# A change to a kernel

A Trainium2 kernel in raw Bass. Each change is traced through the code before it is run; then its result is given, and at the end why.

## The inputs

From the reference program:

~~~python
D_MODEL = 1024
BATCH = 1
SEQ = 128
DEPTH = 2
DEC_BATCH = 1
DEC_SEQ = 512
PAST_LEN = 128
GRID_W = 64
HEAD_DIM = 64
H_NA = 6
H_DN = 4
H_DF = 6
W_NA = H_NA * HEAD_DIM
W_DN = H_DN * HEAD_DIM
W_DF = H_DF * HEAD_DIM
DF_QK = HEAD_DIM // 2
WIN_R = 8
WIN_C = 16
QCB = 16
KCB = 32
CONV_K = 5
CHUNK = 64
Q_BLOCK = 128
D_FF = 2816
N_EXPERTS = 8
TOP_K = 2
MOE_FF = 1408
N_DENSE = (DEPTH + 1) // 2
N_MOE = DEPTH // 2
ALPHA = (2 * DEPTH) ** 0.25
BETA_INIT = (8 * DEPTH) ** -0.25
LN_EPS = 1e-5
RMS_EPS = 1e-6
ROPE_BASE = 10000.0
NEG_INF = -1e30
PROJ_SIZES = (W_NA, W_NA, W_NA, 3 * W_DN, W_DN, 2 * H_DN, 2 * H_DN, W_DF, W_DF, W_DF)
P_IN = 3 * W_NA + 4 * W_DN + 4 * H_DN + 3 * W_DF
kernel_name = 'hybrid_natten_deltanet_diffattn_step'
~~~

The reference program's inputs, by name, type and shape:

~~~text
x_prompt: float32 [1, 128, 1024]
x_sample: float32 [1, 512, 1024]
cache_na_k: float32 [1, 2, 128, 6, 64]
cache_na_v: float32 [1, 2, 128, 6, 64]
cache_df_k: float32 [1, 2, 128, 6, 64]
cache_df_v: float32 [1, 2, 128, 6, 64]
state_dn: float32 [1, 2, 2, 4, 64, 64]
c: float32 [1, 1024]
c_ctx: float32 [1024]
ada_w: float32 [2, 1024, 6144]
ada_b: float32 [2, 6144]
w_in: float32 [2, 1024, 3344]
conv_dn: float32 [2, 5, 768]
a_log_dn: float32 [2, 2, 4]
dt_bias_dn: float32 [2, 2, 4]
onorm_dn: float32 [2, 64]
rpb_na: float32 [2, 6, 15, 31]
lambda_df: float32 [2, 4, 32]
subln_df: float32 [2, 64]
w_out: float32 [2, 1024, 1024]
ln1_g: float32 [2, 1024]
ln1_b: float32 [2, 1024]
ln2_g: float32 [2, 1024]
ln2_b: float32 [2, 1024]
ffn_w_gate: float32 [1, 1024, 2816]
ffn_w_up: float32 [1, 1024, 2816]
ffn_w_down: float32 [1, 2816, 1024]
router_w: float32 [1, 1024, 8]
router_b: float32 [1, 8]
moe_w_gate: float32 [1, 8, 1024, 1408]
moe_w_up: float32 [1, 8, 1024, 1408]
moe_w_down: float32 [1, 8, 1408, 1024]
~~~

## The kernel

This version passes the check below. Parts that the changes do not touch are left out, as marked.

~~~python
import math
from contextlib import ExitStack
import numpy as np
import concourse.bass as bass
from concourse import mybir
ALU = mybir.AluOpType
ACT = mybir.ActivationFunctionType
F32 = mybir.dt.float32
U32 = mybir.dt.uint32
F32R = mybir.dt.float32r
AX = mybir.AxisListType
P = 128
D = 1024
KD = D // P
TILES = 5
TOK = TILES * P
HALF = TOK // 2
DEPTH = 2
HD = 64
H_NA, H_DN, H_DF = 6, 4, 6
W_NA, W_DN, W_DF = H_NA * HD, H_DN * HD, H_DF * HD
DFQ = HD // 2
GRID_W, ROWS = 64, 8
WIN_R, WIN_C = 8, 16
CONV_K = 5
# ... lines 26 to 34 left out
M_SLOTS, M_HI = 8, 4
# ... lines 36 to 38 left out
LN_EPS, RMS_EPS = 1e-5, 1e-6
NEG = -1e30
BANK = 512
KEPT = 11460
ADA_LOADS = 6 * D // P // 2
ADA_FIRST = ADA_LOADS // 3
ADA_UNIT = 4
FEAT_TILES = 18
FEAT_LOADS = FEAT_TILES // 2
TOKM_LOADS = 4
OUT_LOADS = 4
TOKM_ORDER = (TOKM_LOADS, *range(TOKM_LOADS))
NORM_CUTS = (0, BANK, 2 * BANK, 2 * TOK)
FIRST_FEAT = ADA_FIRST
FIRST_TOKM = FIRST_FEAT + FEAT_LOADS
SECOND_ADA = FIRST_TOKM + TOKM_LOADS
FIRST_OUT = SECOND_ADA + ADA_LOADS - ADA_FIRST
LOADS = FIRST_OUT + OUT_LOADS
RING = 4
RING_W = 2 * KD * P
# ... lines 59 to 68 left out
NLEV = 7
# ... lines 70 to 74 left out
PR_SUB, PR_ON = 0, HD
PR_ALOG, PR_DTB = 2 * HD, 2 * HD + 8
PR_LAM = PR_DTB + 8
PR_RB = PR_LAM + 4 * DFQ
PR_CONV = PR_RB + EXPERTS
PR_SC = PR_CONV + 6 * CONV_K
PR_RW = PR_SC + 4
PR_WAB = PR_RW + KD * EXPERTS
# ... lines 83 to 88 stand in the diff
NEAR_AT = [min(max(QCB * b - WIN_C // 2, 0), GRID_W - KCB) for b in range(NEAR_BLOCKS)]
SHIFTS = sorted({QCB * b - at for b, at in enumerate(NEAR_AT)})
NEAR_KEYS = ROWS * KCB
NEAR_W = NEAR_KEYS + P
# ... lines 93 to 99 stand in the diff
    i, j = np.arange(P)[:, None], np.arange(P)[None, :]
    c[:, C_ID:C_ID + P] = i == j
# ... lines 102 to 139 left out
        first = np.clip(q - WIN_C // 2, 0, GRID_W - WIN_C)
# ... lines 141 to 145 left out
        self.eng, self.sem, self.n = eng, sem, 0
# ... lines 147 to 154 left out
def build(nc, x_in, cond_in, ada_bias_in, const_in, par_in, ln_in, ada_in, feat_in, tokm_in, out_in,
          unit_in, down_in, moe_gu_in, moe_down_in, zero_in, ctx_na_k, ctx_na_v, ctx_df_k, ctx_df_v, state_in, table_in,
          y_prompt, y_sample, new_na_k, new_na_v, new_df_k, new_df_v, new_state):
    with ExitStack() as ctx:
# ... lines 159 to 165 left out
        psum = ctx.enter_context(nc.psum_tensor("psum", [P, 8 * BANK], F32))
# ... lines 167 to 172 left out
        def parts(region, *sizes):
            out, at = [], 0
            for n in sizes:
                out.append(region[:, at:at + n])
                at += n
            assert at <= region.shape[1], (at, region.shape)
            return out
        def bank(b, lo=0, hi=BANK):
            return psum[:, b * BANK + lo:b * BANK + hi]
        def heads(ap, n, w=HD):
            return ap.rearrange("p (h d) -> p h d", h=n)
        keep = take(C_KEEP)
        ident, upper, lower, ones, blocks = (keep[:, i * P:(i + 1) * P] for i in range(5))
        iota8 = take(EXPERTS)
        X = take(TILES * D)
        xt = [X[:, t * D:(t + 1) * D] for t in range(TILES)]
        par = take(PR_ALL)
        cond = take(2 * KD)
        mod = take(2 * 6 * KD)
# ... lines 192 to 195 left out
        RL = take(4 * D)
        ring = twin("ring", RING * RING_W)
        slot = [ring[:, s * RING_W:(s + 1) * RING_W] for s in range(RING)]
        HTO = twin("input", KD * TOK)
        HT = HTO.rearrange("p (k t) -> p k t", k=KD)
        O = HTO.rearrange("p (t d) -> p t d", t=TILES)
        R12 = twin("stage", FEAT_TILES * TOK + TILES * VT_W + 11700)
        R1 = R12[:, 0:FEAT_TILES * TOK + TILES * VT_W]
        FT = R1[:, 0:FEAT_TILES * TOK].rearrange("p (i t) -> p i t", i=FEAT_TILES)
        VT = R1[:, FEAT_TILES * TOK:].rearrange("p (t d) -> p t d", t=TILES)
        OT = R1[:, 0:KD * TOK].rearrange("p (k t) -> p k t", k=KD)
        OT_HI = R1[:, KD * TOK:2 * KD * TOK].rearrange("p (k t) -> p k t", k=KD)
# ... lines 208 to 218 left out
        def high(ap):
            return r32(ap).bitcast(F32)
        def r32(ap):
            return bass.AP(twins[ap.tensor.name], ap.offset, ap.ap)
        g_row = [RL[:, 0:D], RL[:, D:2 * D]]
# ... lines 224 to 241 left out
        norms = [r[:, j * TOK:(j + 1) * TOK] for r in (norm_q, norm_k) for j in range(2)]
        ab_hi, ab_lo = parts(ab_both, KD * 16, KD * 16)
        rot = RL[:, 4 * D - BANK:4 * D]
        conv_y = RL[:, 0:2 * TOK]
        perm, cosT, sinT = parts(rope_c, P, 512, 512)
        proj_hi = [R2[:, i * RING_W:(i + 1) * RING_W] for i in range(2)]
# ... lines 248 to 256 stand in the diff
        (z, zr, za, sp, gg, beta, eg, tl, cd, egb) = parts(misc, *[TILES * 8] * 10)
        gct, alog, lamw, lam, mv, rstd, subw, ssq, lampr, wts = parts(
            misc[:, 400:], 80, 8, 2, 1, 10, 5, HD, 50, DFQ, 15)
        nb, sm, rc, cc = (r.rearrange("p (s c) -> p s c", s=SLOTS) for r in parts(misc[:, 80:160], *[6 * SLOTS] * 3, 3 * SLOTS))
        lg, top, idx = parts(misc, *[TILES * EXPERTS] * 3)
        tmp_o, st_x = parts(bPT, 512, 24 * TILES)
# ... lines 263 to 266 left out
        M_HIGH = [m_hi[:, i * RING_W:(i + 1) * RING_W] for i in range(M_HI)]
        M_SLOT = slot + [m_more[:, i * RING_W:(i + 1) * RING_W] for i in range(M_SLOTS - RING)]
# ... lines 269 to 281 left out
        def sem(name):
            return ctx.enter_context(nc.semaphore(name))
# ... lines 284 to 295 left out
        s_ctx_na = sem("ctx_na_keys_in")
        s_ctx_df = sem("ctx_df_keys_in")
        s_ctx_nv = sem("ctx_na_values_in")
        s_ctx_dv = sem("ctx_df_values_in")
        s_kv_out = sem("kv_out")
        s_st_out = sem("state_out")
        ring_used = sem("ring_used")
# ... lines 303 to 308 left out
        s_ss = sem("square_sums")
# ... lines 310 to 313 left out
        s_score = sem("scores")
        s_first = sem("second_map_begun")
        s_pt = sem("probs_turned")
        s_pv = sem("values_mixed")
        s_ot = sem("outputs_turned")
        s_o = sem("out_projected")
        s_gb = sem("gate_rows")
# ... lines 321 to 359 left out
        a_rstd = sem("act_rstd")
        v_var = sem("vec_variances")
# ... lines 362 to 367 left out
        a_ot = sem("act_outputs_high")
        a_oh = sem("act_out_weights_high")
        a_gb = sem("act_gate_rows")
# ... lines 371 to 377 left out
        a_lam = sem("act_lambda")
# ... lines 379 to 389 left out
        v_dn = [sem(f"vec_dn{d}") for d in range(2)]
        v_dec = sem("vec_dn_differences")
        v_st = [sem(f"vec_state{d}") for d in range(2)]
        v_nb = sem("vec_negmax")
# ... lines 394 to 400 stand in the diff
        v_hid = sem("vec_hidden")
        v_acc = sem("vec_unit_added")
# ... lines 403 to 412 left out
        g_ol = sem("pool_out_weights_low")
# ... lines 414 to 418 left out
        def place(l, i):
            return LOADS * l + UNIT_LOADS * units_before(l) + i
        def unit_place(l, u, f):
            return LOADS * (l + 1) + UNIT_LOADS * (units_before(l) + u) + f
        def fixed_slot(i):
            return (i + 3) % RING
        def fixed_landed(l, i):
            s = fixed_slot(i)
            return s_ring[s], 16 * (FIXED_IN_SLOT[s] * l + UNIT_IN_SLOT[s] * units_before(l) + i // RING + 1)
# ... lines 428 to 432 left out
        CREDIT = 3
# ... lines 434 to 448 left out
        NORMS = TILES + 2
        tile_end = [max(n for n, j in enumerate(UNITS) if j[1] == t) for t in range(TILES)]
        N_UNITS = len(UNITS)
# ... lines 452 to 471 left out
        for n, (a, b) in enumerate(dn_units[1:], 1):
            for d, t in ((0, a), (1, b)):
                first_touch[(t, d)] = (d == 0 and n < TILES - t) or (d == 1 and n < t)
# ... lines 475 to 494 stand in the diff
            kind, x = UNITS[u][0], scores_of(u)
            if kind == "prompt near":
                return x[:, 0:3 * P].rearrange("p (n k) -> p n k", n=3)
            if kind == "prompt diff":
                return x[:, 0:2 * BANK].rearrange("p (i k) -> p i k", i=2)[:, :, 0:3 * P].rearrange("p i (n k) -> p i n k", n=3)
            if kind == "near":
# ... lines 501 to 503 left out
        def feature_moves(i, b):
# ... lines 505 to 508 left out
            first = (HALF - P) // GRID_W
# ... lines 510 to 513 left out
        DN_V = 4 + 2 * (NLEV - 1) + 2
# ... lines 515 to 523 left out
        def _(sp):
# ... lines 525 to 528 left out
            for l in range(DEPTH):
# ... lines 530 to 561 left out
                for d in range(2):
                    sp.wait_ge(v_st[d], UNITS_DN * l + 1)
                for d in range(2):
                    for h in range(H_DN):
                        r = (h % 2) * HD
                        sp.dma_start(new_state[l, d, h], states[0][r:r + HD, d, h // 2, r:r + HD]).then_inc(s_st_out, 16)
# ... lines 568 to 573 stand in the diff
                        for w in range(2):
# ... lines 575 to 584 stand in the diff
                sp.dma_start(RL[:, 2 * D:4 * D], ln_in[l, 0]).then_inc(s_ln, 16)
                load(out_in[l, OUT_LOADS - 1], LOADS - 1)
# ... lines 587 to 591 left out
                sp.dma_start(RL[:, 2 * D:4 * D], ln_in[l, 1]).then_inc(s_ln, 16)
# ... lines 593 to 596 left out
                if l == 0:
                    for u in range(DENSE_UNITS):
                        for p in range(UNIT_LOADS):
                            sp.wait_ge(ring_used, unit_place(l, u, p) + 1)
                            if p < UF:
                                src = unit_in[u, p]
                            else:
                                at = sum(DOWN_LOADS[:p - UF]) * BANK
                                src = down_in[u, :, at:at + words(p)]
# ... lines 606 to 639 left out
        def _(pe):
            pe.wait_ge(s_const, 32)
            pe.matmul(bank(7, 0, 8), ident, ident[:, 0:8], start=True, stop=True).then_inc(ring_used, CREDIT)
            for l in range(DEPTH):
# ... lines 644 to 896 left out
                def scores(u):
                    kind, t, m = UNITS[u]
# ... lines 899 to 901 left out
                    if kind == "prompt near":
                        rows = slice(m * HD, (m + 1) * HD)
# ... lines 904 to 906 left out
                    elif kind == "prompt diff":
                        for i in range(2):
                            r = (2 * m + i) * DFQ
                            rows = slice(r, r + DFQ)
                            for n in range(3):
                                mm = pe.matmul(x[:, i * BANK + n * P:i * BANK + (n + 1) * P], FT[rows, 12 + n, 0:P], FT[rows, 15 + n, 0:P],
                                               start=True, stop=True, tile_position=(r, 0))
                    elif kind == "near":
                        pe.wait_ge(s_ctx_na, 16 * (l + 1))
                        b = t - 1
                        at = NEAR_AT[b]
# ... lines 918 to 924 stand in the diff
                        pe.wait_ge(s_bias_in, 16 * (l + 1))
                        for i in range(2):
                            mm = pe.matmul(x[:, i * BANK:i * BANK + NEAR_KEYS], ident, tab[:, 2 * m + i, SHIFTS.index(QCB * b - at), :],
                                           start=False, stop=True)
                    else:
# ... lines 930 to 939 stand in the diff
                        part(1, P, 4 * P)
                        part(1, 4 * P, TOK).then_inc(s_score, 1)
                        pe.wait_ge(s_first, SPLITS * l + sum(j[0] == "diff" for j in UNITS[:u + 1]))
                        mm = part(0, 4 * P, TOK)
                    mm.then_inc(s_score, 2 - (kind == "diff"))
                def turn_probs(u):
                    kind, t, m = UNITS[u]
# ... lines 947 to 958 left out
                def mix_values(u):
                    kind, t, m = UNITS[u]
# ... lines 961 to 982 left out
                    mm.then_inc(s_pv, 1)
                scores(0)
                scores(1)
                for u in range(N_UNITS):
                    if u + 2 < N_UNITS:
                        scores(u + 2)
                    if u:
# ... lines 990 to 1021 stand in the diff
                    for k in range(KD):
                        for m, (x, w) in enumerate(((OT_HI, hi), (OT_HI, lo), (OT, hi))):
                            mm = pe.matmul(bank(n % 4, 0, 256), r32(x[:, k, t * P:(t + 1) * P]), w[:, k, :],
                                           start=(k == 0 and m == 0), stop=(k == KD - 1 and m == 2))
# ... lines 1026 to 1033 stand in the diff
                pe.wait_ge(v_ht, 16 * (l + 1))
                pe.wait_ge(a_ht, 16 * (l + 1))
                for u in range(DENSE_UNITS if l == 0 else 0):
                    U = units_before(l) + u
                    for f in range(UF):
# ... lines 1039 to 1049 left out
                        hi, lo = (r32(w).rearrange("p (i k f) -> p i k f", i=2, k=KD) for w in (hi_at(f, RING_W), slot[f % RING]))
# ... lines 1051 to 1130 left out
            for i in range(ITEMS):
# ... lines 1132 to 1151 left out
                for c in range(DN_LOADS):
# ... lines 1153 to 1157 left out
                    hi, lo = (r32(w) for w in (M_HIGH[q % M_HI], M_SLOT[q % M_SLOTS]))
# ... lines 1159 to 1173 left out
        def _(act):
            act.wait_ge(s_cond, 32)
            link = Links(act, a_link)
            def spread_cond():
# ... lines 1178 to 1183 stand in the diff
                    for k in ks:
                        act.wait_ge(s_tr, 16 * l + 8 * second + k + 1)
                        at = 2 * (3 * KD * second + k)
                        for c, (lo, hi, src) in enumerate(((0, P, bank(2 * (k % 4) + 1, 0, P)), (P, TOK, bank(2 * (k % 4))))):
                            act.activation(HT[:, k, lo:hi], src, ACT.Identity, bias=mod[:, at + c:at + c + 1],
                                           scale=mod[:, at + 2 * KD + c:at + 2 * KD + c + 1]).then_inc(a_ht, 1)
# ... lines 1190 to 1268 left out
                for x in (norm_k, norm_q):
                    act.activation(x, x, ACT.Exp, scale=-0.5).then_inc(a_rs, 1)
                for t in range(TILES):
                    act.wait_ge(s_kvt, 5 * l + t + 1)
                    act.copy(KV[:, t, :], bank(t)).then_inc(a_kv, 1)
                def decays(n, d):
                    act.wait_ge(v_dec, 2 * (UNITS_DN * l + n) + d + 1)
                    link(act.activation(E[:, d], E[:, d], ACT.Abs))
# ... lines 1277 to 1282 stand in the diff
                act.wait_ge(a_tokm, 12 * l + 12)
                act.activation(VT[:, :, 768:1024], VT[:, :, 768:1024], ACT.Silu).then_inc(a_gsil, 1)
                for n in range(UNITS_DN):
                    pb = DN_PE_N * (UNITS_DN * l + n)
                    if n < UNITS_DN - 1:
# ... lines 1288 to 1290 left out
                    for m in range(1, NLEV - 1):
                        if m == ROW_LEVEL and n < UNITS_DN - 1:
                            decays(n + 1, 0)
                        for d in range(2):
                            act.wait_ge(s_dn[d], pb + dn_pe("turn", m))
                            act.copy(XX[:, d], bank(4 * d + 1).rearrange("p (h j) -> p h j", h=4)).then_inc(a_dn[d], 1)
                    if n < UNITS_DN - 1:
                        decays(n + 1, 1)
# ... lines 1299 to 1306 stand in the diff
                    act.wait_ge(v_nb, N_UNITS * l + u + 1)
                    if u >= SLOTS:
                        act.wait_ge(s_pt, N_UNITS * l + u - SLOTS + 1)
                    x, n = scores_of(u), EXPS[kind]
                    for i in range(n):
                        if kind == "diff":
                            src, lo, w = x[:, i * (SET_W - TOK):i * (SET_W - TOK) + TOK], i * TOK, TOK
                        elif kind == "near":
                            src, lo, w = x[:, i * BANK:i * BANK + NEAR_W], i * NEAR_W, NEAR_W
                        else:
                            at = i // 3 * BANK + i % 3 * P
                            src, lo, w = x[:, at:at + P], i * P, P
                        act.activation(prob[s][:, lo:lo + w], src, ACT.Exp, bias=nb[:, s, i:i + 1], accum_out=sm[:, s, i:i + 1]).then_inc(a_exp, 1)
                def move_probs(u):
                    w = P * {"near": 6, "diff": TILES}.get(UNITS[u][0], 3)
                    act.wait_ge(s_pt, N_UNITS * l + u + 1)
                    if u >= 2:
# ... lines 1324 to 1333 stand in the diff
                    move_probs(u)
# ... lines 1335 to 1370 stand in the diff
                        move_input(1, (k,))
                    if l == 0:
                        input_high(k, 1)
                for u in range(DENSE_UNITS if l == 0 else 0):
                    U = units_before(l) + u
                    def weights_high(p):
                        act.wait_ge(*unit_landed(l, u, p))
                        act.wait_ge(ring_used, unit_place(l, u, p) - 1 + CREDIT)
                        act.copy(r32(hi_at(p, words(p))), slot[p % RING][:, 0:words(p)]).then_inc(a_hi, 1)
# ... lines 1380 to 1459 left out
        def _(v):
# ... lines 1461 to 1561 left out
            for l in range(DEPTH):
# ... lines 1563 to 1661 left out
                for j in (2, 3, 0, 1):
                    x = FT[:, 6 + j, :]
                    v.wait_ge(a_rs, 2 * l + (1 if j >= 2 else 2))
# ... lines 1665 to 1670 stand in the diff
                    return bank(b, 0, 4 * w).rearrange("p (h j) -> p h j", h=4)
                def wide(col, w):
                    return col.unsqueeze(2).broadcast_to([P, 4, w])
                def differences(n, d):
                    v.wait_ge(s_row, 2 * (UNITS_DN * l + n) + d + 1)
                    v.wait_ge(g_dec, 4 * (UNITS_DN * l + n))
                    v.tensor_tensor(E[:, d], out4(4 * d + 3), wide(dirs(gct, d, dn_units[n][d]), P), ALU.subtract).then_inc(v_dec, 1)
# ... lines 1678 to 1680 left out
                for n, tiles in enumerate(dn_units):
# ... lines 1682 to 1724 left out
                    for d in range(2):
# ... lines 1726 to 1736 left out
                        else:
                            v.tensor_tensor(o, o, O1[:, d], ALU.add).then_inc(v_dn[d], 1)
                        if n == 1 or n == 0:
                            v.wait_ge(s_state_in, 16 * (l + 1))
                        for h in range(4):
                            r, q = (h % 2) * HD, h // 2
                            blk = S[r:r + HD, d, q, r:r + HD]
                            c = cd[r:r + HD, gcol[d][t] + h:gcol[d][t] + h + 1]
                            ins = v.scalar_tensor_tensor(blk, blk, c, bank(4 * d + 2, q * P + r, q * P + r + HD)[r:r + HD], ALU.mult, ALU.add)
# ... lines 1746 to 1763 stand in the diff
                    v.wait_ge(s_score, 2 * (N_UNITS * l + u + 1))
# ... lines 1765 to 1767 left out
                    if kind == "prompt diff":
                        out = out.rearrange("p (i n) -> p i n", i=2)
                    v.tensor_reduce(out, seen_scores(u), AX.X, ALU.max, negate=True).then_inc(v_nb, 1)
                def combine(u):
                    kind, t, m = UNITS[u]
                    s, n = u % SLOTS, EXPS[kind]
                    v.wait_ge(a_exp, N_EXPS * l + exps_before[u + 1])
                    ins = v.reciprocal(rc[:, s, 0:n], sm[:, s, 0:n])
# ... lines 1776 to 1781 left out
                    for i in range(h):
                        p0, p1 = (prob[s][:, (i + c * h) * w:(i + c * h + 1) * w] for c in range(2))
                        ins = v.scalar_tensor_tensor(p0, p1, cc[:, s, i:i + 1], p0, ALU.mult, ALU.add)
                    ins.then_inc(v_p, 1)
                def outputs(u):
                    kind, t, m = UNITS[u]
# ... lines 1788 to 1791 left out
                    if kind == "diff":
                        v.tensor_scalar(O[:, t, at + m * HD:at + (m + 1) * HD], bank(7, 256, 256 + HD), rc[:, s, 0:1], None, ALU.mult).then_inc(v_o, 1)
                        return
                    n = 2 if kind == "near" else 3
                    if kind == "near":
                        to = O[:, t, 2 * m * HD:2 * (m + 1) * HD].rearrange("p (n d) -> p n d", n=2)
                    else:
                        to = O[:, 0, at:at + W_NA].rearrange("p (n r d) -> p n r d", n=3, r=2)[:, :, m, :]
                    v.tensor_tensor(to, bank(7, 256, 256 + n * HD).rearrange("p (n d) -> p n d", n=n),
# ... lines 1801 to 1854 stand in the diff
                        ins = v.bn_aggr(mv[:, 2 * t:2 * t + 2], stats(t))
                        if n < TILES - 1:
                            link(ins)
                    ins.then_inc(v_var, 1)
                    v.wait_ge(v_var, NORMS * l + TILES + which)
                    for t in order:
                        link(v.scalar_tensor_tensor(xt[t], xt[t], mv[:, 2 * t:2 * t + 1], ln_g, ALU.subtract, ALU.mult))
                    v.wait_ge(a_rstd, NORMS * l + TILES + which)
                    for t in order:
                        v.scalar_tensor_tensor(xt[t], xt[t], rstd[:, t:t + 1], ln_b, ALU.mult, ALU.add).then_inc(done, 1)
                for n in range(20):
                    c, t = n // TILES, n % TILES
                    x = xt[t][:, c * 256:(c + 1) * 256]
                    if n == 0:
                        v.wait_ge(a_gb, 8 * l + 4)
                    v.wait_ge(s_o, 20 * l + n + 1)
                    tmp = tmp_o[:, (n % 2) * 256:(n % 2 + 1) * 256]
                    v.tensor_tensor(tmp, bank(n % 4, 0, 256), g_row[0 if t == 0 else 1][:, c * 256:(c + 1) * 256], ALU.mult).then_inc(v_ps, 1)
                    v.wait_ge(v_ps, 20 * l + n + 1)
# ... lines 1874 to 1879 stand in the diff
                v.wait_ge(a_ada, 4 * ADA_LOADS * (l + 1))
# ... lines 1881 to 1885 left out
                for u in range(DENSE_UNITS if l == 0 else 0):
# ... lines 1887 to 1895 left out
                    def add(g):
# ... lines 1897 to 1960 left out
        def _(pool):
# ... lines 1962 to 1993 left out
            for l in range(DEPTH):
# ... lines 1995 to 2021 left out
                for n, tiles in enumerate(dn_units):
                    vb, gb = (c * (UNITS_DN * l + n) for c in (DN_V, DN_G))
                    def last_rows(d):
# ... lines 2025 to 2028 left out
                        pool.tensor_tensor(VB[:, d].rearrange("p (h j) -> p h j", h=4), KV[:, t, 256:512].rearrange("p (h j) -> p h j", h=4),
                                           bt.unsqueeze(2).broadcast_to([P, 4, HD]), ALU.mult).then_inc(g_dn[d], 1)
                        pool.tensor_tensor(KTL[:, d].rearrange("p (h j) -> p h j", h=4), KV[:, t, 0:256].rearrange("p (h j) -> p h j", h=4),
                                           tl[:, gcol[d][t]:gcol[d][t] + 4].unsqueeze(2).broadcast_to([P, 4, HD]), ALU.mult).then_inc(g_dn[d], 1)
                    for d in range(2):
                        last_rows(d)
                    for d in range(2):
                        pool.wait_ge(v_dn[d], vb + 2)
                        pool.tensor_tensor(XX[:, d], id4, AS[:, d], ALU.subtract).then_inc(g_dn[d], 1)
# ... lines 2038 to 2044 stand in the diff
                if l == 1:
# ... lines 2046 to 2050 left out
                pool.tensor_tensor(acc_r.rearrange("p (n j) -> p n j", j=P), zero40, zero40, ALU.subtract).then_inc(g_acc, 1)
# ... lines 2052 to 2137 left out
~~~

## The check

Each version is built for the chip and then run in the instruction-level simulator with its race detector on. The run must end, and the outputs must be finite and agree with the reference within bounds. A version can fail by a data race, a semaphore race, a deadlock, NaN or inf, wrong values, a read of memory that it has not written, or a refusal by the build. The simulator fills memory that was never written with NaN and refuses most reads of bytes that still belong to an earlier tile.

## Change 1, to the kernel above

~~~diff
--- before.py
+++ after.py
@@ -83,6 +83,11 @@
 PR_ALL = PR_WAB + KD * 16
 VT_W = 1040
 HALF_R2 = 27216
+LOG_SET, LOG_EXP_SET = 5, 6
+SQUARE, SUM, SCALE, REFINE, APPLY, GATE, WEIGH = range(7)
+NORM_STEP = {1: SQUARE, 3: SUM, 4: SCALE, 5: REFINE, 6: APPLY, 7: GATE, 8: WEIGH}
+NORM_ROOT = 4
+TURNS = [("all", 0), ("near", 4), ("near", 1), ("near", 2), ("near", 3)] + [("rest", t) for t in range(1, TILES)]
 UNITS_DN = 5
 QCB, KCB = 16, 32
 NEAR_BLOCKS = GRID_W // QCB
@@ -93,7 +98,7 @@
 SET_W = 3 * BANK
 SLOTS = 3
 PT_W = 2 * NEAR_W
-UNITS = [("prompt near", 0, r) for r in range(2)] + [("prompt diff", 0, r) for r in range(2)]
+UNITS = [("prompt diff", 0, r) for r in range(2)] + [("prompt near", 0, r) for r in range(2)]
 UNITS += [u for t in range(1, TILES) for p in range(H_NA // 2) for u in (("diff", t, 2 * p), ("near", t, p), ("diff", t, 2 * p + 1))]
 def constants():
     c = np.zeros((P, C_ALL), np.float32)
@@ -248,9 +253,10 @@
         row_first = R1[:, 0:2 * 256]
         row_second = R2[:, 2 * NLEV * P + 6 * 8 * P + TILES * 2 * W_DN:][:, 0:2 * 256]
         scond = R2[:, 2 * NLEV * P + 6 * 8 * P + TILES * 2 * W_DN + 512:][:, 0:KD * 32]
-        TT, _, bP, bPT, sqo, msf, msg = parts(
+        TT, ctx_keys, bP, bPT, sqo, msf, msg = parts(
             R2, H_NA * len(SHIFTS) * NEAR_KEYS, 768, SLOTS * 2 * TOK, 2 * PT_W, (H_DN + H_DF) * HD, *[TILES * (H_DN + H_DF)] * 2)
         tab = TT.rearrange("p (h s k) -> p h s k", h=H_NA, s=len(SHIFTS))
+        KX = ctx_keys.rearrange("p (i k) -> p i k", i=6)
         prob = [bP[:, s * 2 * TOK:(s + 1) * 2 * TOK] for s in range(SLOTS)]
         probT = [bPT[:, s * PT_W:(s + 1) * PT_W] for s in range(2)]
         NV = R1[:, 6 * TOK:6 * TOK + NEAR_BLOCKS * 2 * W_NA].rearrange("p (b g d) -> p b g d", b=NEAR_BLOCKS, g=2)
@@ -394,7 +400,9 @@
         v_p = sem("vec_probs")
         v_o = sem("vec_out")
         v_ot = sem("vec_outputs_low")
+        v_gated = sem("vec_outputs_gated")
         v_fin = sem("vec_mixed")
+        v_ol = sem("vec_first_out_weights_low")
         v_x1 = sem("vec_x1")
         v_ps = sem("vec_out_read")
         v_lam = sem("vec_lambda_sums")
@@ -475,20 +483,26 @@
         gcol = [[d * 20 + t * 4 for t in range(TILES)] for d in range(2)]
         def query_scale(i):
             return HD ** -0.5 if i < 3 else DFQ ** -0.5 if 12 <= i < 15 else 1.0
-        def turned_outputs(out, t, g):
-            if t and g == 0:
-                near_to = out[:, 0:3, P:TOK].rearrange("p k (r c) -> p k r c", c=GRID_W)[:, :, :, QCB * (t - 1):QCB * t]
-                return [(near_to, lambda n: bank(n % 4, 0, 3 * P).rearrange("p (k r c) -> p k r c", k=3, r=ROWS)),
-                        (out[:, 3, t * P:(t + 1) * P], lambda n: bank(n % 4, 3 * P, 4 * P))]
-            return [(out[:, 4 * g:4 * g + 4, t * P:(t + 1) * P], lambda n: bank(n % 4).rearrange("p (k j) -> p k j", k=4))]
-        def moves_before(n):
-            return sum(1 + (t > 0 and g == 0) for t in range(TILES) for g in range(2) if 2 * t + g < n)
-        MOVES = moves_before(2 * TILES)
+        def turned(n):
+            kind, t = TURNS[n]
+            k, count, at = {"all": (0, KD, 4 * BANK), "near": (0, 3, t % 4 * BANK), "rest": (3, KD - 3, (4 if t % 2 else 6) * BANK)}[kind]
+            return kind, t, k, psum[:, at:at + count * P]
+        def turned_to(out, n):
+            kind, t, k, src = turned(n)
+            if kind != "near":
+                return out[:, k:KD, t * P:(t + 1) * P], src.rearrange("p (k j) -> p k j", j=P)
+            near_to = out[:, 0:3, P:TOK].rearrange("p k (r c) -> p k r c", c=GRID_W)[:, :, :, QCB * (t - 1):QCB * t]
+            return near_to, src.rearrange("p (k r c) -> p k r c", k=3, r=ROWS)
+        def turns_seen(t):
+            return 2 if t == 0 else TURNS.index(("rest", t)) + 1
+        def gate_bank(second, j):
+            return 4 + j if second else 6 + j % 2
+        LAST_NEAR = max(n for n, j in enumerate(UNITS) if j[0] == "near")
         EXPS = {"prompt near": 3, "prompt diff": 6, "near": 2, "diff": 2}
         exps_before = [sum(EXPS[j[0]] for j in UNITS[:n]) for n in range(N_UNITS + 1)]
         N_EXPS = exps_before[-1]
         SPLITS = sum(j[0] == "diff" for j in UNITS)
-        LAST_PROMPT_NA, LAST_PROMPT_DF = 1, 3
+        LAST_PROMPT_DF, LAST_PROMPT_NA = 1, 3
         def scores_of(u):
             return psum[:, u % 2 * SET_W:(u % 2 + 1) * SET_W]
         def seen_scores(u):
@@ -568,6 +582,8 @@
                 for d in range(2):
                     sp.wait_ge(v_dn[d], DN_V * UNITS_DN * l + DN_V * UNITS_DN)
                     sp.wait_ge(s_dn[d], DN_PE_N * UNITS_DN * l + DN_PE_N * UNITS_DN)
+                sp.dma_start(KX[:, 3:6, :], ctx_df_k[l]).then_inc(s_ctx_df, 16)
+                sp.dma_start(KX[:, 0:3, :], ctx_na_k[l]).then_inc(s_ctx_na, 16)
                 sp.dma_start(TT, table_in[l]).then_inc(s_bias_in, 16)
                 for b, at in enumerate(NEAR_AT):
                     for e in range(2):
@@ -575,10 +591,7 @@
                             to = (2 * w + e) * KCB
                             sp.dma_start(NV[to:to + KCB, b], VT[e * GRID_W + at:e * GRID_W + at + KCB, 1 + w::2, 0:W_NA]).then_inc(s_near_v, 16)
                 sp.wait_ge(s_kv_out, 64 * (l + 1))
-                for src, first, last, s in ((ctx_na_k, 3, LAST_PROMPT_NA, s_ctx_na), (ctx_df_k, 15, LAST_PROMPT_DF, s_ctx_df)):
-                    sp.wait_ge(s_score, 2 * (N_UNITS * l + last + 1))
-                    sp.dma_start(FT[:, first:first + 3, 0:P], src[l]).then_inc(s, 16)
-                for src, at, last, s in ((ctx_na_v, 0, LAST_PROMPT_NA, s_ctx_nv), (ctx_df_v, W_NA, LAST_PROMPT_DF, s_ctx_dv)):
+                for src, at, last, s in ((ctx_df_v, W_NA, LAST_PROMPT_DF, s_ctx_dv), (ctx_na_v, 0, LAST_PROMPT_NA, s_ctx_nv)):
                     sp.wait_ge(s_pv, N_UNITS * l + last + 1)
                     sp.dma_start(VT[:, 0, at:at + W_NA], src[l]).then_inc(s, 16)
                 sp.wait_ge(s_st_out, 128 * (l + 1))
@@ -918,7 +931,7 @@
                         for i in range(2):
                             rows = slice(i * HD, (i + 1) * HD)
                             q = FT[rows, m, t * P:(t + 1) * P]
-                            pe.matmul(x[:, i * BANK + NEAR_KEYS:i * BANK + NEAR_W], q, FT[rows, 3 + m, 0:P],
+                            pe.matmul(x[:, i * BANK + NEAR_KEYS:i * BANK + NEAR_W], q, KX[rows, m, :],
                                       start=True, stop=True, tile_position=(i * HD, 0))
                             near_keys = FT[rows, 3 + m, P:TOK].rearrange("p (r c) -> p r c", c=GRID_W)[:, :, at:at + KCB]
                             pe.matmul(x[:, i * BANK:i * BANK + NEAR_KEYS], q, near_keys, start=True, stop=False, tile_position=(i * HD, 0))
@@ -930,10 +943,11 @@
                         pe.wait_ge(s_ctx_df, 16 * (l + 1))
                         r = [(m % 2 * 2 + i) * DFQ for i in range(2)]
                         q, k = ([FT[r[i]:r[i] + DFQ, c + m // 2] for i in range(2)] for c in (12, 15))
+                        cached = [KX[r[i]:r[i] + DFQ, 3 + m // 2, :] for i in range(2)]
                         def part(i, lo, hi):
                             at = i * (SET_W - TOK)
-                            src = P + lo if lo < 4 * P else 0
-                            return pe.matmul(x[:, at + lo:at + hi], q[i][:, t * P:(t + 1) * P], k[i][:, src:src + hi - lo],
+                            keys = k[i][:, P + lo:P + hi] if lo < 4 * P else cached[i]
+                            return pe.matmul(x[:, at + lo:at + hi], q[i][:, t * P:(t + 1) * P], keys,
                                              start=True, stop=True, tile_position=(r[i], 0))
                         part(1, 0, P).then_inc(s_first, 1)
                         part(0, 0, 4 * P)
@@ -990,32 +1004,45 @@
                         mix_values(u - 1)
                     turn_probs(u)
                 mix_values(N_UNITS - 1)
-                for t in range(TILES):
-                    pe.wait_ge(v_fin, TILES * l + t + 1)
+                def turn_outputs(n):
+                    kind, t, first, _ = turned(n)
+                    if kind == "near":
+                        pe.wait_ge(v_o, N_UNITS * l + tile_end[t] + 1)
+                    else:
+                        pe.wait_ge(v_fin, TILES * l + t + 1)
+                    to = turned(n)[3]
+                    for j in range(to.shape[1] // P):
+                        mm = pe.transpose(to[:, j * P:(j + 1) * P], O[:, t, (first + j) * P:(first + j + 1) * P], ident)
+                    mm.then_inc(s_ot, 1)
+                def turned_low(n):
+                    pe.wait_ge(v_ot, len(TURNS) * l + n + 1)
+                def gate_rows(second, c):
                     for g in range(2):
-                        n = 2 * t + g
-                        if n >= 4:
-                            pe.wait_ge(v_ot, MOVES * l + moves_before(n - 3))
+                        if c and not second:
+                            pe.wait_ge(a_gb, 8 * l + g + 1)
                         for j in range(4):
                             k = 4 * g + j
-                            mm = pe.transpose(bank(n % 4, j * P, (j + 1) * P), O[:, t, k * P:(k + 1) * P], ident)
-                        mm.then_inc(s_ot, 1)
-                def gate_rows(second):
-                    for c in range(2):
-                        for g in range(2):
-                            for j in range(4):
-                                k = 4 * g + j
-                                m = 2 * (KD * (5 if second else 2) + k) + c
-                                mm = pe.matmul(bank(4 + 2 * c + g, j * P, (j + 1) * P), mod[:, m:m + 1].broadcast_to([P, P]),
-                                               ident, start=True, stop=True)
-                            mm.then_inc(s_gb, 1)
+                            m = 2 * (KD * (5 if second else 2) + k) + c
+                            mm = pe.matmul(bank(gate_bank(second, 2 * c + g), j * P, (j + 1) * P), mod[:, m:m + 1].broadcast_to([P, P]),
+                                           ident, start=True, stop=True)
+                        mm.then_inc(s_gb, 1)
+                for n in range(TILES):
+                    turn_outputs(n)
                 pe.wait_ge(a_ada, 4 * ADA_LOADS * (l + 1))
-                gate_rows(0)
-                pe.wait_ge(v_ot, MOVES * (l + 1))
+                pe.wait_ge(v_o, N_UNITS * (l + 1))
+                gate_rows(0, 0)
+                turned_low(0)
+                turn_outputs(5)
+                gate_rows(0, 1)
                 for n in range(20):
                     c, t = n // TILES, n % TILES
                     if t == 0:
-                        pe.wait_ge(g_ol, OUT_LOADS * l + c + 1)
+                        if c == 0:
+                            pe.wait_ge(v_ol, l + 1)
+                        else:
+                            pe.wait_ge(g_ol, (OUT_LOADS - 1) * l + c)
+                    if c == 0:
+                        turned_low(turns_seen(t) - 1)
                     if n >= 4:
                         pe.wait_ge(v_ps, 20 * l + n - 3)
                     hi, lo = (r32(w).rearrange("p (k f) -> p k f", k=KD) for w in (proj_hi[c % 2], slot[fixed_slot(FIRST_OUT + c)]))
@@ -1026,8 +1053,13 @@
                             if k == 0 and t == 0 and c and m == 0:
                                 mm.then_inc(ring_used, 1)
                     mm.then_inc(s_o, 1)
+                    if c == 0 and t < 3:
+                        if t == 0:
+                            pe.wait_ge(a_gb, 8 * l + 4)
+                        turn_outputs(6 + t)
                 pe.wait_ge(a_gb, 8 * l + 4)
-                gate_rows(1)
+                for c in range(2):
+                    gate_rows(1, c)
                 pe.wait_ge(v_x1, TILES * (l + 1))
                 pe.wait_ge(a_gb, 8 * (l + 1))
                 turn_input(1)
@@ -1178,6 +1210,8 @@
                 act.activation(scond.rearrange("p (k r c) -> p k r c", k=KD, r=16),
                                cond.rearrange("p (k c) -> p k c", k=KD).unsqueeze(2).broadcast_to([P, KD, 16, 2]),
                                ACT.Silu).then_inc(s_scond, 1)
+            def load_tables(which):
+                act.add_instruction(mybir.InstLoadActFuncSet(name=nc.get_next_instruction_name(), act_func_set_id=which, ins=[], outs=[]))
             spread_cond()
             for l in range(DEPTH):
                 def move_input(second, ks):
@@ -1277,6 +1311,8 @@
                     act.activation(E[:, d], E[:, d], ACT.Exp, scale=-1.0).then_inc(a_dec, 1)
                 for d in range(2):
                     decays(0, d)
+                act.wait_ge(v_lam, l + 1)
+                act.activation(lamw, lamw, ACT.Exp).then_inc(a_lam, 1)
                 act.wait_ge(v_x2, mixed_before(l))
                 spread_cond()
                 act.wait_ge(v_tokm, 13 * l + 13)
@@ -1299,8 +1335,6 @@
                     for d in range(2):
                         act.wait_ge(s_dn[d], pb + DN_PE_N - 1)
                         act.copy(VN[:, d], bank(4 * d, 0, 256)).then_inc(a_dn[d], 1)
-                act.wait_ge(v_lam, l + 1)
-                act.activation(lamw, lamw, ACT.Exp).then_inc(a_lam, 1)
                 def exps(u):
                     kind, t, m = UNITS[u]
                     s = u % SLOTS
@@ -1324,10 +1358,15 @@
                         act.wait_ge(s_pv, N_UNITS * l + u - 1)
                     act.copy(probT[u % 2][:, 0:w], psum[:, 6 * BANK:6 * BANK + w]).then_inc(a_pt, 1)
                 def output_norm(t):
-                    ss = ssq[:, t * (H_DN + H_DF):(t + 1) * (H_DN + H_DF)]
+                    ss, y = (x[:, t * (H_DN + H_DF):(t + 1) * (H_DN + H_DF)] for x in (ssq, msf))
                     act.wait_ge(v_var, NORMS * l + t + 1)
-                    link(act.activation(ss, ss, ACT.Ln))
-                    act.activation(ss, ss, ACT.Exp, scale=-0.5).then_inc(a_rstd, 1)
+                    link(act.activation(y, ss, ACT.Ln))
+                    act.activation(y, y, ACT.Exp, scale=-0.5).then_inc(a_rstd, 1)
+                def out_high(c):
+                    act.wait_ge(*fixed_landed(l, FIRST_OUT + c))
+                    act.wait_ge(ring_used, place(l, FIRST_OUT + c) - 1 + CREDIT)
+                    act.copy(r32(proj_hi[c % 2]), slot[fixed_slot(FIRST_OUT + c)]).then_inc(a_oh, 1)
+                load_tables(LOG_EXP_SET)
                 exps(0)
                 exps(1)
                 for u in range(N_UNITS):
@@ -1335,36 +1374,41 @@
                     if u + 2 < N_UNITS:
                         exps(u + 2)
                     for t in range(TILES - 1):
-                        if u == tile_end[t] + 2:
+                        if u == tile_end[t] + 1 + NORM_ROOT:
                             output_norm(t)
-                def out_high(c):
-                    act.wait_ge(*fixed_landed(l, FIRST_OUT + c))
-                    act.wait_ge(ring_used, place(l, FIRST_OUT + c) - 1 + CREDIT)
-                    act.copy(r32(proj_hi[c % 2]), slot[fixed_slot(FIRST_OUT + c)]).then_inc(a_oh, 1)
-                act.wait_ge(s_pv, N_UNITS * (l + 1))
-                out_high(0)
+                    if u == N_UNITS - 2:
+                        act.wait_ge(s_score, 2 * (N_UNITS * l + LAST_NEAR + 1))
+                        out_high(0)
+                def outputs_high(*turns):
+                    for n in turns:
+                        act.wait_ge(s_ot, len(TURNS) * l + n + 1)
+                        to, src = turned_to(OT_HI, n)
+                        act.copy(r32(to), src).then_inc(a_ot, 1)
+                def move_gate_rows(second, c):
+                    for g in range(2):
+                        j = 2 * c + g
+                        act.wait_ge(s_gb, 8 * l + 4 * second + j + 1)
+                        act.copy(g_row[c][:, g * BANK:(g + 1) * BANK], bank(gate_bank(second, j))).then_inc(a_gb, 1)
+                outputs_high(0, 1, 2, 3, 4)
                 output_norm(TILES - 1)
-                for n in range(10):
-                    t, g = n // 2, n % 2
-                    act.wait_ge(s_ot, 10 * l + n + 1)
-                    for to, src in turned_outputs(OT_HI, t, g):
-                        act.copy(r32(to), src(n)).then_inc(a_ot, 1)
-                def move_gate_rows(second):
-                    for c in range(2):
-                        for g in range(2):
-                            act.wait_ge(s_gb, 8 * l + 4 * second + 2 * c + g + 1)
-                            act.copy(g_row[c][:, g * BANK:(g + 1) * BANK], bank(4 + 2 * c + g)).then_inc(a_gb, 1)
                 for d in range(2):
                     act.wait_ge(v_st[d], UNITS_DN * (l + 1))
-                move_gate_rows(0)
-                for c in range(1, OUT_LOADS):
+                move_gate_rows(0, 0)
+                outputs_high(5)
+                move_gate_rows(0, 1)
+                outputs_high(6)
+                out_high(1)
+                outputs_high(7, 8)
+                for c in range(2, OUT_LOADS):
                     out_high(c)
                 def deviations(which):
+                    load_tables(LOG_SET)
                     act.wait_ge(v_var, NORMS * l + TILES + which)
                     link(act.activation(rstd, mv.rearrange("p (t c) -> p t c", t=TILES)[:, :, 1], ACT.Ln, bias=LN_EPS))
                     act.activation(rstd, rstd, ACT.Exp, scale=-0.5).then_inc(a_rstd, 1)
                 act.wait_ge(v_ps, 20 * (l + 1))
-                move_gate_rows(1)
+                for c in range(2):
+                    move_gate_rows(1, c)
                 deviations(1)
                 for k in range(KD):
                     if k % 2:
@@ -1665,6 +1709,14 @@
                     v.scalar_tensor_tensor(x, x, HD ** -0.5 if j < 2 else 1.0, norms[j], ALU.mult, ALU.mult).then_inc(v_norm, 1)
                 def dirs(ap, d, t):
                     return ap[:, gcol[d][t]:gcol[d][t] + 4]
+                lp = par[:, PR_LAM:PR_LAM + 4 * DFQ].rearrange("p (i f) -> p i f", i=4)
+                for i in range(2):
+                    link(v.tensor_tensor(lampr[:, 0:DFQ], lp[:, 2 * i], lp[:, 2 * i + 1], ALU.mult))
+                    ins = v.tensor_reduce(lamw[:, i:i + 1], lampr[:, 0:DFQ], AX.X, ALU.add)
+                    if i:
+                        ins.then_inc(v_lam, 1)
+                    else:
+                        link(ins)
                 v.wait_ge(v_gates, GATE_STEPS * l + HAS_BETA)
                 id4 = ident.unsqueeze(1).broadcast_to([P, 4, P])
                 def out4(b, w=P):
@@ -1746,18 +1798,6 @@
                             if h < 3:
                                 link(ins)
                         ins.then_inc(v_st[d], 1)
-                lp = par[:, PR_LAM:PR_LAM + 4 * DFQ].rearrange("p (i f) -> p i f", i=4)
-                for i in range(2):
-                    link(v.tensor_tensor(lampr[:, 0:DFQ], lp[:, 2 * i], lp[:, 2 * i + 1], ALU.mult))
-                    ins = v.tensor_reduce(lamw[:, i:i + 1], lampr[:, 0:DFQ], AX.X, ALU.add)
-                    if i:
-                        ins.then_inc(v_lam, 1)
-                    else:
-                        link(ins)
-                v.wait_ge(a_lam, l + 1)
-                link(v.tensor_tensor(lam, lamw[:, 1:2], lamw[:, 0:1], ALU.subtract))
-                link(v.tensor_tensor(lam, lam, par[:, PR_SC:PR_SC + 1], ALU.subtract))
-                link(v.tensor_scalar(subw, par[:, PR_SUB:PR_SUB + HD], par[:, PR_SC + 1:PR_SC + 2], None, ALU.mult))
                 def maxima(u):
                     kind, t, m = UNITS[u]
                     s, n = u % SLOTS, EXPS[kind]
@@ -1801,54 +1841,69 @@
                                     rc[:, s, 0:n].unsqueeze(2).broadcast_to([P, n, HD]), ALU.mult).then_inc(v_o, 1)
                 nh = H_DN + H_DF
                 v.wait_ge(a_gsil, l + 1)
-                def square_sums(t):
+                def norm_step(t, step):
+                    ss, y, mg = (x[:, t * nh:(t + 1) * nh] for x in (ssq, msf, msg))
                     o = O[:, t, W_NA:D]
-                    v.wait_ge(v_o, N_UNITS * l + tile_end[t] + 1)
-                    for d in range(2):
-                        v.wait_ge(v_dn[d], DN_V * UNITS_DN * (l + 1))
-                    link(v.tensor_tensor(sqo, o, o, ALU.mult))
-                    ss, mf, mg = (x[:, t * nh:(t + 1) * nh] for x in (ssq, msf, msg))
-                    link(v.tensor_reduce(ss, heads(sqo, nh), AX.X, ALU.add))
-                    link(v.tensor_scalar(ss, ss, 1.0 / HD, RMS_EPS, ALU.mult, ALU.add))
-                    link(v.tensor_scalar(mf, ss, 2.0 ** 62, 2.0 ** -64, ALU.is_lt, ALU.max))
-                    link(v.tensor_scalar(mg, ss, 2.0 ** 62, 2.0 ** -32, ALU.is_lt, ALU.max))
-                    v.tensor_tensor(ss, ss, mf, ALU.mult).then_inc(v_var, 1)
-                def normalize(t):
-                    v.wait_ge(a_rstd, NORMS * l + t + 1)
-                    ss, mg = (x[:, t * nh:(t + 1) * nh] for x in (ssq, msg))
-                    link(v.tensor_tensor(ss, ss, mg, ALU.mult))
-                    o = O[:, t, W_NA:D]
-                    link(v.tensor_tensor(heads(o, nh), heads(o, nh), ss.unsqueeze(2).broadcast_to([P, nh, HD]), ALU.mult))
                     od, oc = O[:, t, W_NA:W_NA + W_DN], O[:, t, W_NA + W_DN:D]
-                    link(v.tensor_tensor(heads(od, H_DN), heads(od, H_DN), par[:, PR_ON:PR_ON + HD].unsqueeze(1).broadcast_to([P, H_DN, HD]), ALU.mult))
-                    link(v.tensor_tensor(od, od, VT[:, t, 768:1024], ALU.mult))
-                    v.tensor_tensor(heads(oc, H_DF), heads(oc, H_DF), subw.unsqueeze(1).broadcast_to([P, H_DF, HD]), ALU.mult).then_inc(v_fin, 1)
+                    if step == SQUARE:
+                        v.wait_ge(v_o, N_UNITS * l + tile_end[t] + 1)
+                        for d in range(2):
+                            v.wait_ge(v_dn[d], DN_V * UNITS_DN * (l + 1))
+                        link(v.tensor_tensor(sqo, o, o, ALU.mult))
+                    elif step == SUM:
+                        link(v.tensor_reduce(ss, heads(sqo, nh), AX.X, ALU.add))
+                    elif step == SCALE:
+                        link(v.tensor_scalar(ss, ss, 1.0 / HD, RMS_EPS, ALU.mult, ALU.add))
+                        link(v.tensor_scalar(y, ss, 2.0 ** 62, 2.0 ** -64, ALU.is_lt, ALU.max))
+                        link(v.tensor_scalar(mg, ss, 2.0 ** 62, 2.0 ** -32, ALU.is_lt, ALU.max))
+                        v.tensor_tensor(ss, ss, y, ALU.mult).then_inc(v_var, 1)
+                    elif step == REFINE:
+                        v.wait_ge(a_rstd, NORMS * l + t + 1)
+                        link(v.scalar_tensor_tensor(ss, ss, -0.5, y, ALU.mult, ALU.mult))
+                        link(v.tensor_tensor(ss, ss, y, ALU.mult))
+                        link(v.scalar_tensor_tensor(y, ss, 1.5, y, ALU.add, ALU.mult))
+                        link(v.tensor_tensor(y, y, mg, ALU.mult))
+                    elif step == APPLY:
+                        link(v.tensor_tensor(heads(o, nh), heads(o, nh), y.unsqueeze(2).broadcast_to([P, nh, HD]), ALU.mult))
+                    elif step == GATE:
+                        link(v.tensor_tensor(heads(od, H_DN), heads(od, H_DN), par[:, PR_ON:PR_ON + HD].unsqueeze(1).broadcast_to([P, H_DN, HD]), ALU.mult))
+                        v.tensor_tensor(od, od, VT[:, t, 768:1024], ALU.mult).then_inc(v_gated, 1)
+                    else:
+                        v.wait_ge(v_gated, TILES * l + t + 1)
+                        v.tensor_tensor(heads(oc, H_DF), heads(oc, H_DF), subw.unsqueeze(1).broadcast_to([P, H_DF, HD]), ALU.mult).then_inc(v_fin, 1)
+                v.wait_ge(a_lam, l + 1)
+                link(v.tensor_tensor(lam, lamw[:, 1:2], lamw[:, 0:1], ALU.subtract))
+                link(v.tensor_tensor(lam, lam, par[:, PR_SC:PR_SC + 1], ALU.subtract))
+                link(v.tensor_scalar(subw, par[:, PR_SUB:PR_SUB + HD], par[:, PR_SC + 1:PR_SC + 2], None, ALU.mult))
                 maxima(0)
                 maxima(1)
                 combine(0)
                 for u in range(N_UNITS):
                     if u:
                         outputs(u - 1)
-                    for t in range(TILES - 1):
-                        if u == tile_end[t] + 2:
-                            square_sums(t)
-                        if u == tile_end[t] + 4:
-                            normalize(t)
                     if u + 2 < N_UNITS:
                         maxima(u + 2)
                     if u + 1 < N_UNITS:
                         combine(u + 1)
+                    for t in range(TILES - 1):
+                        if u - tile_end[t] - 1 in NORM_STEP:
+                            norm_step(t, NORM_STEP[u - tile_end[t] - 1])
+                w = slot[fixed_slot(FIRST_OUT)]
+                v.wait_ge(a_oh, OUT_LOADS * l + 1)
+                v.tensor_tensor(r32(w), w, high(proj_hi[0]), ALU.subtract).then_inc(v_ol, 1)
                 outputs(N_UNITS - 1)
-                square_sums(TILES - 1)
-                def outputs_low(t):
-                    for g in range(2):
-                        n = 2 * t + g
-                        v.wait_ge(a_ot, MOVES * l + moves_before(n + 1))
-                        for (to, src), (hi, _) in zip(turned_outputs(OT, t, g), turned_outputs(OT_HI, t, g)):
-                            v.tensor_tensor(r32(to), src(n), high(hi), ALU.subtract).then_inc(v_ot, 1)
-                normalize(TILES - 1)
-                for t in range(TILES):
-                    outputs_low(t)
+                def outputs_low(*turns):
+                    for n in turns:
+                        v.wait_ge(a_ot, len(TURNS) * l + n + 1)
+                        to, src = turned_to(OT, n)
+                        v.tensor_tensor(r32(to), src, high(turned_to(OT_HI, n)[0]), ALU.subtract).then_inc(v_ot, 1)
+                outputs_low(0, 1)
+                for step in (SQUARE, SUM, SCALE):
+                    norm_step(TILES - 1, step)
+                outputs_low(2, 3, 4, 5)
+                for step in (REFINE, APPLY, GATE, WEIGH):
+                    norm_step(TILES - 1, step)
+                outputs_low(6)
                 def layer_norms(which, done, stats, order):
                     for n, t in enumerate(order):
                         carry(v)
@@ -1874,6 +1929,8 @@
                     link(v.scalar_tensor_tensor(x, x, ALPHA, tmp, ALU.mult, ALU.add))
                     at = 6 * (4 * t + c)
                     link(v.bn_stats(st_x[:, at:at + 6], x))
+                    if n < 2:
+                        outputs_low(7 + n)
                 v.wait_ge(s_ln, 32 * l + 16)
                 layer_norms(1, v_x1, lambda t: st_x[:, 24 * t:24 * t + 24], range(TILES))
                 v.wait_ge(v_x1, TILES * (l + 1))
@@ -2038,7 +2095,7 @@
                     if n < UNITS_DN - 1:
                         for d in range(2):
                             factors(n + 1, d)
-                for c in range(OUT_LOADS):
+                for c in range(1, OUT_LOADS):
                     pool.wait_ge(a_oh, OUT_LOADS * l + c + 1)
                     w = slot[fixed_slot(FIRST_OUT + c)]
                     pool.tensor_tensor(r32(w), w, high(proj_hi[c % 2]), ALU.subtract).then_inc(g_ol, 1)
~~~

### Trace

1. The hunks in order:
- Constants: `NORM_STEP`, `TURNS` (9 entries), prompt diff units before prompt near.
- `KX` names the 768 columns between `TT` and `bP`. Semaphores `v_gated` and `v_ol` appear.
- `turned`, `turned_to`, `turns_seen`, `gate_bank` replace the move helpers.
- SP: context keys go to `KX`; value loads swap order.
- PE: keys from `KX`, new turn order, gate rows in banks 6 and 7, turns 6 to 8 inside the output projection.
- ACT: table loads, earlier lambda Exp, `out_high(0)` at u = 38, root written to `msf`.
- DVE: earlier lambda sums, norm in seven steps, first weights' low part, new `outputs_low` places. Pool starts at c = 1.

2. Do the new units agree with their constants? There are 4 + 4*9 = 40 units. Diff units are 0 and 1, near units 2 and 3, which matches `LAST_PROMPT_DF, LAST_PROMPT_NA = 1, 3`. SP waits for `s_pv` 2 before `ctx_df_v` overwrites the diff values, then 4 for the others. The k outputs were waited for through `s_kv_out`. No unit from 0 to 3 needs these loads, so no cycle forms.

3. Which bytes does `KX` own? `SHIFTS` is 0, 8, 16, so `TT` has 6*3*256 = 4608 columns; `KX` is 4608 to 5376 and `bP` starts at 5376. DeltaNet buffers lie there earlier. Both DMAs stand after the complete `v_dn` and `s_dn` waits, beside the `TT` load. PE waits for `s_ctx_df` or `s_ctx_na` before reading. In `part`, lo = P, hi = 4P gives keys 256 to 640; lo = 4P gives the 128 cached columns. Shapes agree.

4. Units 0 and 1 now write banks 0, 1 and 3, 4, where the near units wrote only 0 and 3. Can a DeltaNet read of bank 1 or 4 still be open? Bank 1's ACT copies into `XX` and bank 4's into `VN` feed later PE work. The other reads and the guard at the top of `scores` are left out; the printed lines show no fault, and this stays a residual doubt.

5. Lambda. `lamw` is misc 488 to 490 and `lampr` 620 to 652, apart from the first 400 gate columns. DVE posts `v_lam` before its first `differences`; ACT waits for it after `decays(0, d)`, so it is already on the way. `lam` is read after `a_lam`. `subw` is linked before any WEIGH.

6. Norm steps. `tile_end` is 3, 12, 21, 30, 39. Tile 0 runs SQUARE at u = 5, SUM 7, SCALE 8, REFINE 9, APPLY 10, GATE 11, WEIGH 12. Tile 1 starts at 14, so `sqo` is not shared. Tile 3 ends at u = 39, inside the loop. ACT takes the root at u = tile_end + 5 = 8, the same u as SCALE. Can that lock? DVE at u = 8 needs exps up to 9, issued by ACT at u = 7, and scores 10, which need exps 8. It does not lock; REFINE at 9 needs exps 10, which ACT issues before the root.
The formula is y*(1.5 - 0.5*ss*y*y), then times `mg`: a Newton step for the reciprocal root. `msf` held the factor, whose last read posts `v_var` before ACT overwrites it. WEIGH waits for `v_gated`, so `v_fin` covers GATE too.

7. `out_high(0)` writes R2 0 to 2048, inside the table. `LAST_NEAR` is 38, and the wait is `s_score` 2*39, posted by the last table matmul of unit 38 (a near unit adds 2). The reads are over. DVE then waits for `a_oh` 4l+1 and posts `v_ol`; PE waits for `v_ol` l+1. Pool now adds 3 per layer, and PE waits for 3l+c. ACT's later rewrite of `proj_hi[0]` needs the `ring_used` step at c = 1, after PE's use and hence after the DVE read.

8. PSUM banks of the turns. Turn 0 uses 4 and 5; near 4, 1, 2, 3 use banks 0, 1, 2, 3; rest 1 uses 4, 5, rest 2 uses 6, 7, rest 3 uses 4, 5, rest 4 uses 6, 7. No 128-column transpose crosses a bank. Turn 0 follows `mix_values(39)`, whose probabilities imply that scores 39 were read. Gate rows in 6, 7 follow `v_o` for all units. The second pair waits for `a_gb` 8l+1 and 8l+2. Turn 5 follows `turned_low(0)`. Turn 6 waits for `a_gb` 8l+4. Turn 7 follows `v_ot` 6, and turn 8 follows `v_ot` 7. DVE reads each turn only after `a_ot`, so the bank collision that the Trainium skill's PSUM page describes between ACT and DVE reads is excluded.

9. Are the output operands complete? `near_to` scatters block t over all rows, so tile 1 needs all four near turns. `turns_seen(1)` is 6 and PE waits for `v_ot` 6; tiles 2, 3, 4 wait for 7, 8, 9. Tile 0 waits for 2, which also frees bank 0 of the near 4 turn.

10. Does this tail lock? DVE: low 0, 1, then SCALE(4), low 2 to 5, WEIGH(4), low 6, projection n = 0, low 7, n = 1, low 8. ACT: high 0 to 4, root 4, gates, high 5, gates, high 6, `out_high(1)`, high 7, 8. PE issues turn 6 after n = 0, turn 7 after n = 1, turn 8 after n = 2. PE at n = 3 needs low 7, which needs DVE's n = 0 and `s_o` 1; at n = 4 it needs low 8, which needs `s_o` 2. `out_high(1)` needs only loads before `FIRST_OUT` used. Everything advances.

11. Overwrites. `OT` and `OT_HI` end at column 10240 of R1, below `VT` at 11520, so GATE(4) still reads its silu values. ACT's first `OT_HI` write follows `s_ot`, hence all value mixing. Second gate rows use banks 4 to 7 after every turn was consumed.

12. Table loads. `LOG_EXP_SET` precedes Ln and Exp; the skill's ScalarE page says the back end puts loads before functions that need them, which covers the Exp after `LOG_SET`. Whether the inserted instruction and two more semaphores are accepted cannot be counted from the print.

13. No fault is established. The riskiest access is the projection and turn reuse of banks 0 to 7, closed by `turned_low(turns_seen(t) - 1)` and the `a_gb` wait. Units 0 and 1 in banks 1 and 4 remain the leading doubt. The forecast is a pass.

Verdict before the run: it passes the check (chance of passing: 77 in 100).

### Result

The version passed the check. It also gave the right result on a Trainium2 chip.

## Why change 1 passed

A near version failed with a data race:

~~~text
RaceCondition: Single-core race (core 0)
WRITE(stage_rounded) without proper synchronization with prior op READ(stage_rounded) which is PE instruction #3850, but this WRITE is only synchronized with PE instructions through #3845.
Prior Instruction I-5863 :  PE Matmult wait:S[vec_outputs_low]>=5 out=[dt.float32@psum_set+512:[[4096, 128], [1, 256]]] in=[dt.float32r@stage_rounded_set+16720:[[28420, 128], [1, 256]], dt.float32r@stage_rounded_set+5248:[[28420, 128], [1, 128]]] start_tensor_calc=True stop_tensor_calc=False tile_size=(128, 128) tile_position=(0, 0) 
[cut]
~~~

From that version to this one (the hunks that bear on the fault; 3 others are left out):

~~~diff
--- before.py
+++ after.py
@@ -88,4 +88,5 @@
 NORM_STEP = {1: SQUARE, 3: SUM, 4: SCALE, 5: REFINE, 6: APPLY, 7: GATE, 8: WEIGH}
 NORM_ROOT = 4
+TURNS = [("all", 0), ("near", 4), ("near", 1), ("near", 2), ("near", 3)] + [("rest", t) for t in range(1, TILES)]
 UNITS_DN = 5
 QCB, KCB = 16, 32
@@ -483,13 +484,16 @@
         def query_scale(i):
             return HD ** -0.5 if i < 3 else DFQ ** -0.5 if 12 <= i < 15 else 1.0
-        def turned_outputs(out, t, g):
-            if t and g == 0:
-                near_to = out[:, 0:3, P:TOK].rearrange("p k (r c) -> p k r c", c=GRID_W)[:, :, :, QCB * (t - 1):QCB * t]
-                return [(near_to, lambda n: bank(4 + n % 2, 0, 3 * P).rearrange("p (k r c) -> p k r c", k=3, r=ROWS)),
-                        (out[:, 3, t * P:(t + 1) * P], lambda n: bank(4 + n % 2, 3 * P, 4 * P))]
-            return [(out[:, 4 * g:4 * g + 4, t * P:(t + 1) * P], lambda n: bank(4 + n % 2).rearrange("p (k j) -> p k j", k=4))]
-        def moves_before(n):
-            return sum(1 + (t > 0 and g == 0) for t in range(TILES) for g in range(2) if 2 * t + g < n)
-        MOVES = moves_before(2 * TILES)
+        def turned(n):
+            kind, t = TURNS[n]
+            k, count, at = {"all": (0, KD, 4 * BANK), "near": (0, 3, t % 4 * BANK), "rest": (3, KD - 3, (4 if t % 2 else 6) * BANK)}[kind]
+            return kind, t, k, psum[:, at:at + count * P]
+        def turned_to(out, n):
+            kind, t, k, src = turned(n)
+            if kind != "near":
+                return out[:, k:KD, t * P:(t + 1) * P], src.rearrange("p (k j) -> p k j", j=P)
+            near_to = out[:, 0:3, P:TOK].rearrange("p k (r c) -> p k r c", c=GRID_W)[:, :, :, QCB * (t - 1):QCB * t]
+            return near_to, src.rearrange("p (k r c) -> p k r c", k=3, r=ROWS)
+        def turns_seen(t):
+            return 2 if t == 0 else TURNS.index(("rest", t)) + 1
         def gate_bank(second, j):
             return 4 + j if second else 6 + j % 2
@@ -1001,14 +1005,16 @@
                     turn_probs(u)
                 mix_values(N_UNITS - 1)
-                def turn_outputs(t):
-                    pe.wait_ge(v_fin, TILES * l + t + 1)
-                    for g in range(2):
-                        n = 2 * t + g
-                        if n >= 2:
-                            pe.wait_ge(v_ot, MOVES * l + moves_before(n - 1))
-                        for j in range(4):
-                            k = 4 * g + j
-                            mm = pe.transpose(bank(4 + n % 2, j * P, (j + 1) * P), O[:, t, k * P:(k + 1) * P], ident)
-                        mm.then_inc(s_ot, 1)
+                def turn_outputs(n):
+                    kind, t, first, _ = turned(n)
+                    if kind == "near":
+                        pe.wait_ge(v_o, N_UNITS * l + tile_end[t] + 1)
+                    else:
+                        pe.wait_ge(v_fin, TILES * l + t + 1)
+                    to = turned(n)[3]
+                    for j in range(to.shape[1] // P):
+                        mm = pe.transpose(to[:, j * P:(j + 1) * P], O[:, t, (first + j) * P:(first + j + 1) * P], ident)
+                    mm.then_inc(s_ot, 1)
+                def turned_low(n):
+                    pe.wait_ge(v_ot, len(TURNS) * l + n + 1)
                 def gate_rows(second, c):
                     for g in range(2):
@@ -1021,9 +1027,11 @@
                                            ident, start=True, stop=True)
                         mm.then_inc(s_gb, 1)
-                turn_outputs(0)
+                for n in range(TILES):
+                    turn_outputs(n)
                 pe.wait_ge(a_ada, 4 * ADA_LOADS * (l + 1))
                 pe.wait_ge(v_o, N_UNITS * (l + 1))
                 gate_rows(0, 0)
-                turn_outputs(1)
+                turned_low(0)
+                turn_outputs(5)
                 gate_rows(0, 1)
                 for n in range(20):
@@ -1035,5 +1043,5 @@
                             pe.wait_ge(g_ol, (OUT_LOADS - 1) * l + c)
                     if c == 0:
-                        pe.wait_ge(v_ot, MOVES * l + moves_before(2 * t + 2))
+                        turned_low(turns_seen(t) - 1)
                     if n >= 4:
                         pe.wait_ge(v_ps, 20 * l + n - 3)
@@ -1046,6 +1054,8 @@
                                 mm.then_inc(ring_used, 1)
                     mm.then_inc(s_o, 1)
-                    if c == 0 and t + 2 < TILES:
-                        turn_outputs(t + 2)
+                    if c == 0 and t < 3:
+                        if t == 0:
+                            pe.wait_ge(a_gb, 8 * l + 4)
+                        turn_outputs(6 + t)
                 pe.wait_ge(a_gb, 8 * l + 4)
                 for c in range(2):
@@ -1370,10 +1380,9 @@
                         act.wait_ge(s_score, 2 * (N_UNITS * l + LAST_NEAR + 1))
                         out_high(0)
-                def outputs_high(t):
-                    for g in range(2):
-                        n = 2 * t + g
-                        act.wait_ge(s_ot, 10 * l + n + 1)
-                        for to, src in turned_outputs(OT_HI, t, g):
-                            act.copy(r32(to), src(n)).then_inc(a_ot, 1)
+                def outputs_high(*turns):
+                    for n in turns:
+                        act.wait_ge(s_ot, len(TURNS) * l + n + 1)
+                        to, src = turned_to(OT_HI, n)
+                        act.copy(r32(to), src).then_inc(a_ot, 1)
                 def move_gate_rows(second, c):
                     for g in range(2):
~~~

The risky place is the near part of the turned outputs. `near_to` puts `QCB` columns of every grid row into `out[:, 0:3, P:TOK]`, so a near turn of one block writes token columns belonging to tiles 1 to 4. The rule comes from the code: a projection of tile 1 needs all four near turns, and none may write afterwards.

Here `TURNS` puts the four near turns at 1 to 4, and `turned_low(turns_seen(t) - 1)` makes tile 1 wait for `v_ot` 6. Later "rest" turns write only k 3 to 7 of their own tile. Each low write follows its high write through `a_ot`, so both operands are complete.

The near version turned a whole tile at a time and, for tile 1, waited for `moves_before(4)` = 2 + 2 + 1 = 5, the message's `S[vec_outputs_low]>=5`. Its operand at 5248 is 5120 + 128: `OT_HI`, k = 0, tile 1. `turn_outputs(t + 2)` had already turned tile 2 after n = 0, and the scattered copy of tile 2 hits those columns. The write is likely ACT's `act.copy(r32(to), src(n))` for tile 2; the message cuts off before naming it. It was ordered only after PE #3845, not after the read #3850. Its values were not run to a comparison.

The trace in hindsight. The forecast was right. Step 9 decided it: near blocks scatter over all rows, so tile 1 needs four near turns, and `turns_seen(1)` is 6. It argued completeness; that no near write follows the reads comes from the same wait. Steps 8 and 10 recount correctly for banks and for `v_ot` 6 to 9. 

Step 4 rested on left-out reads and on the hidden guard at the top of `scores`; step 12 on the builder's acceptance. The pass settles both for the build and simulator, and the chip run gave the right result.

To carry over. When copies scatter one block over columns that several tiles' matmuls read, check that the first such matmul waits for the scattered writes of all blocks, not merely for its own tile's.
